# Rescheduling of the first modulation products and RMS reciprocals, and of the last Q tile's normalisation into the first attention head

A Trainium2 kernel in raw Bass, reviewed for correctness before it was run.

## The reference

~~~python
import jax, jax.numpy as jnp
from jax import lax
import numpy as np
D_MODEL = 1024
BATCH = 1
SEQ = 1024
DEPTH = 2
N_A_LAYERS = DEPTH // 2
N_B_LAYERS = DEPTH - N_A_LAYERS
CHUNK = 128
GMLP_WIDTH = 2 * D_MODEL
GMLP_GROUPS = 8
N_HEADS = 16
HEAD_DIM = D_MODEL // N_HEADS
D_FF = 4 * D_MODEL
Q_BLOCK = 128
MOD_INIT = 0.5
EPS = 1e-6
kernel_name = "yoco_gmlp_stickbreaking_hybrid"
def _rmsnorm(x, g):
    xf = x.astype(jnp.float32)
    y = xf * lax.rsqrt(jnp.mean(xf * xf, axis=-1, keepdims=True) + EPS)
    return (y * g.astype(jnp.float32)).astype(x.dtype)
def _modulate(h, shift, scale):
    return h * (1 + scale[:, None, :]) + shift[:, None, :]
def _gmlp_mixer(h, w_in, v_norm_g, w_s, b_s, w_out):
    B, S, _ = h.shape
    uv = jax.nn.gelu(h @ w_in, approximate=False)
    u, v = jnp.split(uv, 2, axis=-1)
    v = _rmsnorm(v, v_norm_g)
    n_chunks = S // CHUNK
    v = v.reshape(B, n_chunks, CHUNK, GMLP_GROUPS, GMLP_WIDTH // GMLP_GROUPS)
    w_causal = jnp.tril(w_s)
    z = jnp.einsum("gts,bnsgc->bntgc", w_causal, v) + b_s.T[None, None, :, :, None]
    z = z.reshape(B, S, GMLP_WIDTH)
    return (u * z) @ w_out
def _stick_breaking(q, k, v):
    S = q.shape[2]
    scale = HEAD_DIM ** -0.5
    outs = []
    for blk in range(S // Q_BLOCK):
        t0 = blk * Q_BLOCK
        n_keys = t0 + Q_BLOCK
        qb = q[:, :, t0:n_keys]
        kb = k[:, :, :n_keys]
        vb = v[:, :, :n_keys]
        z = jnp.einsum("bhtd,bhsd->bhts", qb, kb,
                       preferred_element_type=jnp.float32) * scale
        t_pos = t0 + jnp.arange(Q_BLOCK)[:, None]
        s_pos = jnp.arange(n_keys)[None, :]
        causal = s_pos < t_pos
        log_beta = jax.nn.log_sigmoid(z)
        log_keep = jnp.where(causal, jax.nn.log_sigmoid(-z), 0.0)
        between = lax.cumsum(log_keep, axis=3, reverse=True) - log_keep
        weights = jnp.where(causal, jnp.exp(log_beta + between), 0.0)
        outs.append(jnp.einsum("bhts,bhsd->bhtd", weights.astype(vb.dtype), vb))
    return jnp.concatenate(outs, axis=2)
def setup_inputs(seed: int = 0) -> dict:
    key = jax.random.key(seed)
    ks = jax.random.split(key, 20)
    D = D_MODEL
    W = GMLP_WIDTH
    def nrm(k, shape, s):
        return jax.random.normal(k, shape, jnp.float32) * s
    return {
        "x": nrm(ks[0], (BATCH, SEQ, D), 1.0),
        "c": nrm(ks[1], (BATCH, D), 1.0),
        "mod_w": nrm(ks[2], (DEPTH, D, 6 * D), MOD_INIT * D ** -0.5),
        "mod_b": nrm(ks[3], (DEPTH, 6 * D), 0.02),
        "norm_g": 1.0 + nrm(ks[4], (DEPTH, 2, D), 0.02),
        "mlp_w_up": nrm(ks[5], (DEPTH, D, D_FF), D ** -0.5),
        "mlp_w_down": nrm(ks[6], (DEPTH, D_FF, D), D_FF ** -0.5),
        "a_w_in": nrm(ks[7], (N_A_LAYERS, D, 2 * W), D ** -0.5),
        "a_v_norm_g": 1.0 + nrm(ks[8], (N_A_LAYERS, W), 0.02),
        "a_w_spatial": nrm(ks[9], (N_A_LAYERS, GMLP_GROUPS, CHUNK, CHUNK), CHUNK ** -0.5),
        "a_b_spatial": 1.0 + nrm(ks[10], (N_A_LAYERS, GMLP_GROUPS, CHUNK), 0.02),
        "a_w_out": nrm(ks[11], (N_A_LAYERS, W, D), W ** -0.5),
        "kv_mod_w": nrm(ks[12], (D, 2 * D), MOD_INIT * D ** -0.5),
        "kv_mod_b": nrm(ks[13], (2 * D,), 0.02),
        "kv_norm_g": 1.0 + nrm(ks[14], (D,), 0.02),
        "kv_w": nrm(ks[15], (D, 2 * D), D ** -0.5),
        "k_norm_g": 1.0 + nrm(ks[16], (HEAD_DIM,), 0.02),
        "b_w_q": nrm(ks[17], (N_B_LAYERS, D, D), D ** -0.5),
        "q_norm_g": 1.0 + nrm(ks[18], (N_B_LAYERS, HEAD_DIM), 0.02),
        "b_w_out": nrm(ks[19], (N_B_LAYERS, D, D), D ** -0.5),
    }
def reference(x, c, mod_w, mod_b, norm_g, mlp_w_up, mlp_w_down, a_w_in, a_v_norm_g,
              a_w_spatial, a_b_spatial, a_w_out, kv_mod_w, kv_mod_b, kv_norm_g, kv_w,
              k_norm_g, b_w_q, q_norm_g, b_w_out):
    B, S, D = x.shape
    k_shared = None
    v_shared = None
    for layer in range(DEPTH):
        mod = c @ mod_w[layer] + mod_b[layer]
        sh1, sc1, g1, sh2, sc2, g2 = jnp.split(mod, 6, axis=-1)
        h = _modulate(_rmsnorm(x, norm_g[layer, 0]), sh1, sc1)
        if layer < N_A_LAYERS:
            i = layer
            y = _gmlp_mixer(h, a_w_in[i], a_v_norm_g[i], a_w_spatial[i],
                            a_b_spatial[i], a_w_out[i])
        else:
            j = layer - N_A_LAYERS
            q = (h @ b_w_q[j]).reshape(B, S, N_HEADS, HEAD_DIM)
            q = _rmsnorm(q, q_norm_g[j]).transpose(0, 2, 1, 3)
            o = _stick_breaking(q, k_shared, v_shared)
            y = o.transpose(0, 2, 1, 3).reshape(B, S, D) @ b_w_out[j]
        x = x + g1[:, None, :] * y
        h = _modulate(_rmsnorm(x, norm_g[layer, 1]), sh2, sc2)
        y = jnp.square(jax.nn.relu(h @ mlp_w_up[layer])) @ mlp_w_down[layer]
        x = x + g2[:, None, :] * y
        if layer == N_A_LAYERS - 1:
            kv_shift, kv_scale = jnp.split(c @ kv_mod_w + kv_mod_b, 2, axis=-1)
            hk = _modulate(_rmsnorm(x, kv_norm_g), kv_shift, kv_scale)
            k_all, v_all = jnp.split(hk @ kv_w, 2, axis=-1)
            k_shared = _rmsnorm(k_all.reshape(B, S, N_HEADS, HEAD_DIM),
                                k_norm_g).transpose(0, 2, 1, 3)
            v_shared = v_all.reshape(B, S, N_HEADS, HEAD_DIM).transpose(0, 2, 1, 3)
    return x
_drawn_inputs = setup_inputs
def setup_inputs(seed=0):
    import zlib
    import numpy as np
    out = dict(_drawn_inputs(seed))
    spreads = {}
    factors = {'norm_g': 2.775,
     'a_v_norm_g': 8.0,
     'a_b_spatial': 7.583,
     'kv_mod_b': 6.496,
     'kv_norm_g': 8.0,
     'k_norm_g': 8.0,
     'q_norm_g': 8.0}
    for name, (base, spread) in spreads.items():
        noise = np.random.default_rng([zlib.crc32(name.encode()), seed]).standard_normal(out[name].shape)
        drawn = base * np.exp(spread * noise) if base else spread * noise
        out[name] = __import__('jax').numpy.asarray(drawn.astype(out[name].dtype))
    for name, factor in factors.items():
        out[name] = (out[name] * factor).astype(out[name].dtype)
    return out
~~~

## The kernel before

This version passed the check below.

Parts that the change does not touch are left out, as marked.

~~~python
import numpy as np
from contextlib import ExitStack
import concourse.bass as bass
from concourse import mybir
F32 = mybir.dt.float32
F32R = mybir.dt.float32r
ACT = mybir.ActivationFunctionType
ALU = mybir.AluOpType
AX = mybir.AxisListType
P = 128
D = 1024
S = 1024
KT = D // P
HALF = S // 2
W = 2 * D
GROUPS = 8
CHUNK = 128
NCHUNK = S // CHUNK
CT = W // P
FF = 4 * D
HEADS = 16
HD = D // HEADS
EPS = 1e-6
RING = 4
AHEAD = 3
T_V = 0
T_U = T_V + W // P
T_G = T_U + W // P
T_M0 = T_G + W // P
T_KV_V = T_M0 + 2 * (FF // P)
T_K = T_KV_V + D // P
T_Q = T_K + D // P
T_O = T_Q + D // P
T_M1 = T_O + D // P
TILES = T_M1 + 2 * (FF // P)
(SH1A, SC1A, G1A, SH2A, SC2A, G2A, SHKV, SCKV, SH1B, SC1B, G1B, SH2B, SC2B, G2B) = range(0, 14 * KT, KT)
MODS = 14 * KT
MOD_FIRST = 2 * KT
NORMS = ((SH1A, SC1A), (SH2A, SC2A), (SHKV, SCKV), (SH1B, SC1B), (SH2B, SC2B))
U_V = 0
U_SP = U_V + W // P // 2 * NCHUNK
U_U = U_SP + 2 * NCHUNK
U_G = U_U + W // P // 2 * NCHUNK
U_M0 = U_G + 4 + 3 * 12 + 8
U_KV_V = U_M0 + 8 * 12
U_K = U_KV_V + 4 * NCHUNK
U_Q = U_K + KT
U_O = U_Q + KT
# ... lines 49 to 73 left out
STRIP = [sum((KT - j) * P for j in range(b)) for b in range(KT + 1)]
STRIPS = [7, 6, 5, 4, 0, 1, 2, 3]
PIECES = [(k, part, min((KT - b) * P - part * HALF, HALF)) for k, b in enumerate(STRIPS)
          for part in range(1 if b >= 4 else 2)]
GROUP = [(g, j) for g in (1, 0) for j in range(KT - 1, 4 * g - 1, -1)]
STEPS = len(GROUP)
POOL_SHARES, DVE_SHARES = [0, 1, 2, 3, 4, 6], [5, 7]
# ... lines 81 to 105 left out
def build(nc, xT, cT, wt, modw, modb, ng, vg, qkg, spw, spb, out):
    with ExitStack() as ctx:
# ... lines 108 to 116 left out
        sem = {n: ctx.enter_context(nc.semaphore(n)) for n in sem_names}
# ... lines 118 to 120 left out
        KB = 1024
        RX, RB, RH, RR, RW, RC = 0, 32 * KB, 96 * KB, 160 * KB, 192 * KB, 200 * KB
        X = at("X", [P, KT, S], F32, RX)
        H_HI = at("H_HI", [P, KT, S], F32R, RH)
        H_LO = at("H_LO", [P, KT, S], F32R, RH + 32 * KB)
        W_HI = at("W_HI", [P, 8, RING * P], F32R, RR)
        W_LO = at("W_LO", [P, 8, RING * P], F32R, RR + 16 * KB)
        RAW = at("RAW", [P, 2, 1024], F32, RW)
        MODRAW = at("MODRAW", [P, 8, P], F32, RC)
# ... lines 130 to 134 left out
        MODACC = small("MODACC", 2 * P)
        ONES = small("ONES", P)
        MODV = small("MODV", MODS)
        MODB = small("MODB", MODS)
        NG = small("NG", 5 * KT)
        GS = small("GS", 5 * KT)
        QKG = small("QKG", 2)
        CC = small("CC", KT)
        BS = small("BS", GROUPS)
        IDENT = small("IDENT", P)
        EPSC = small("EPSC", 1)
        ROOT = small("ROOT", 3)
        SS = small("SS", KT)
        RSTDV = small("RSTDV", KT)
        assert co[0] <= 212800, co[0]
        RS = at("RS", [P, S], F32, RB + 12 * KB)
        TT = at("TT", [P, 4, HALF], F32, RB + 4 * KB)
        HF = at("HF", [P, 4, HALF], F32, RB + 16 * KB)
        SUMSQ = at("SUMSQ", [P, S], F32, RB)
        SQ = at("SQ", [P, 2, S], F32, RB + 24 * KB)
        V = at("V", [P, NCHUNK, W], F32, RB)
        UZ_HI = [at(f"UZ_HI{e}", [P, 4, S], F32R, RH + 32 * KB * e) for e in range(2)]
        UZ_LO = [at(f"UZ_LO{e}", [P, 4, S], F32R, RH + 32 * KB * e + 16 * KB) for e in range(2)]
        HID_HI = [at(f"HID_HI{e}", [P, 4, S], F32R, RB + 32 * KB * e) for e in range(2)]
        HID_LO = [at(f"HID_LO{e}", [P, 4, S], F32R, RB + 32 * KB * e + 16 * KB) for e in range(2)]
        MOD0 = at("MOD0", [P, MOD_FIRST, 8, P], F32, RH)
        WS_HI = at("WS_HI", [P, GROUPS, CHUNK], F32R, RX)
        WS_LO = at("WS_LO", [P, GROUPS, CHUNK], F32R, RX + 4 * KB)
        VC_HI = at("VC_HI", [P, 3, W // 2], F32R, RX + 8 * KB)
        VC_LO = at("VC_LO", [P, 3, W // 2], F32R, RX + 20 * KB)
        GBC = at("GBC", [P, W], F32, RX + 24 * KB)
        VSQ = at("VSQ", [P, 2, 2 * P], F32, RX + 8 * KB)
        VSS = at("VSS", [P, NCHUNK, W // P // 2], F32, RX + 10 * KB)
        WS_RAW = at("WS_RAW", [P, GROUPS, CHUNK], F32, RX + 16 * KB)
        KSQ = at("KSQ", [P, S], F32, RB + 32 * KB)
        KRAW = at("KRAW", [P, 2, S], F32, RB + 36 * KB)
        KN = at("KN", [P, S], F32, RB + 44 * KB)
        KOUT = at("KOUT", [P, 2, S], F32R, RB + 48 * KB)
        VST = at("VST", [P, 2, 4, 2 * HD], F32R, RB + 56 * KB)
        BLK = at("BLK", [P, P], F32, RB + 60 * KB)
        QK = at("QK", [P, 4, S], F32R, RX)
        A = at("A", [P, 2, STRIP[KT]], F32, RH)
        KEEP = at("KEEP", [P, 4, S + 8], F32, RH + 36 * KB)
        VH = at("VH", [P, 2, NCHUNK, 2 * HD], F32R, RH + 36 * KB + 4 * (S + 8) * 4)
        AT_HI = at("AT_HI", [P, 3, HALF], F32R, RX + 16 * KB)
        AT_LO = at("AT_LO", [P, 3, HALF], F32R, RX + 22 * KB)
        OSUM = at("OSUM", [P, HALF], F32, RX + 28 * KB)
        SUMSQ3 = at("SUMSQ3", [P, S], F32, RH)
        SQ3 = at("SQ3", [P, 2, S], F32, RH + 4 * KB)
        OT_HI = at("OT_HI", [P, KT, S], F32R, RB)
        OT_LO = at("OT_LO", [P, KT, S], F32R, RB + 32 * KB)
        PS = ctx.enter_context(nc.psum_tensor("PS", [P, 8, HALF], F32))
        STAT = PS[:, 4:6, :]
        MODPS = PS[:, 6, 0:MODS]
# ... lines 189 to 192 left out
        XD = nc.dram_tensor("x_scratch", [P, KT, S], F32).ap()
        VD = nc.dram_tensor("v_scratch", [HEADS, NCHUNK, P, 2 * HD], F32).ap()
        QKD = nc.dram_tensor("qk_scratch", [KT, P, 4, S], F32).ap()
# ... lines 196 to 207 left out
        def load_mod(sp, j):
            if j.i is not None or j.c >= 1:
                sp.wait_ge(sem["mod_red"], (j + MOD_FIRST).v)
            sp.dma_start(MODRAW[:], modw[(j + MOD_FIRST).v]).then_inc(sem["mod_in"], 16)
        def cut_hi(act, n):
            act.wait_ge(sem[f"raw_in{n % 2}"], ((n // 2) * 16 + 16).v)
            if n.i is not None or n.c >= RING:
                act.wait_ge(sem["acc_full"], read_before(n).v)
            act.activation(ring_view(W_HI, n), raw_view(n), ACT.Copy).then_inc(sem["w_hi"], 1)
        def cut_lo(dve, n):
            dve.wait_ge(sem["w_hi"], (n + 1).v)
            dve.tensor_tensor(ring_view(W_LO, n), raw_view(n), ring_view(W_HI, n).bitcast(F32),
                              ALU.subtract).then_inc(sem["w_lo"], 1)
        def mod_reduce(dve, j):
            dve.wait_ge(sem["mod_mul"], (j + 1).v)
            dve.wait_ge(sem["mod_mm"], (j + MOD_FIRST - 1).v)
            dve.tensor_reduce(MODACC[:, (j % 2) * P:(j % 2 + 1) * P], MODRAW[:].rearrange("p k c -> p c k"),
                              AX.X, ALU.add).then_inc(sem["mod_red"], 1)
# ... lines 226 to 232 left out
        def _(sp):
# ... lines 234 to 280 left out
            sp.wait_ge(sem["acc_free"], freed(U_M0 + 95))
            sp.dma_start(XD[:], X[:]).then_inc(sem["x_spilled"], 16)
            for u in range(4 * NCHUNK):
                pair, chunk = divmod(u, NCHUNK)
                if chunk in (1, 7):
                    load_raw(sp, Count(T_KV_V + 2 * pair + (chunk == 7) + 5))
                sp.wait_ge(sem["acc_free"], freed(U_KV_V + u))
                sp.dma_start(VD[4 * pair:4 * pair + 4, chunk].rearrange("h p d -> p h d"),
                             VST[:, chunk % 2, :, :].bitcast(F32)).then_inc(sem[f"vs_out{chunk % 2}"], 16)
            for kind, t0, c0 in ((1, T_K, 0), (0, T_Q, KT)):
                for j in range(KT):
                    load_raw(sp, Count(t0 + j + 5))
                    sp.wait_ge(sem["kq_lo"], c0 + j + 1)
                    sp.dma_start(QKD[j, :, 2 * kind:2 * kind + 2, :], KOUT[:].bitcast(F32)).then_inc(sem["kq_out"], 16)
                    if kind == 0 and j == 1:
                        sp.wait_ge(sem["kq_out"], 16 * (KT + 1))
                        sp.wait_ge(sem["x_spilled"], 16)
                        sp.wait_ge(sem["t_mul"], 16 * 4)
                        for par in range(2):
                            sp.dma_start(QK[64 * par:64 * par + 64, :, :].bitcast(F32),
                                         QKD[0, 64 * par:64 * par + 64]).then_inc(sem[f"qk_in{par}"], 16)
            sp.wait_ge(sem["kq_out"], 16 * 2 * KT)
            for b in range(2):
                sp.wait_ge(sem[f"vs_out{b}"], 16 * 2 * NCHUNK)
            def load_v(h, par):
                sp.dma_start(VH[:, par, :, :].bitcast(F32), VD[h.v].rearrange("c p d -> p c d")).then_inc(sem[f"v_in{par}"], 16)
            sp.wait_ge(sem["acc_full"], U_O)
            for par in range(2):
                load_v(Count(par), par)
            with sp.Fori(0, 7) as i:
                for par in range(2):
                    h = Count(par, 2, i)
                    sp.wait_ge(sem["z_full"], ((h + 1) * STEPS).v)
                    sp.dma_start(QK[64 * par:64 * par + 64, :, :].bitcast(F32), QKD[Count(1, 1, i).v, 64 * par:64 * par + 64]
                                 ).then_inc(sem[f"qk_in{par}"], 16)
                    sp.wait_ge(sem["av_done"], ((h + 1) * STEPS).v)
                    load_v(h + 2, par)
            sp.wait_ge(sem["z_full"], HEADS * STEPS)
# ... lines 319 to 333 left out
        def _(pool):
            pool.memset(ONES[:], 1.0).then_inc(sem["consts"], 1)
            pool.memset(EPSC[:], EPS).then_inc(sem["consts"], 1)
            pool.memset(IDENT[:], 0.0).then_inc(sem["ident_ok"], 1)
            pool.wait_ge(sem["ident_ok"], 1)
            pool.affine_select(out=IDENT[:], in_=IDENT[:], compare_op=ALU.not_equal, fill=1.0, base=0,
                               pattern=[[-1, P]], channel_multiplier=1).then_inc(sem["ident_ok"], 1)
            cb = CC[:].unsqueeze(2).to_broadcast([P, 8, P])
            pool.wait_ge(sem["small_in"], 80)
            for m in range(MOD_FIRST):
                if m % 5:
                    pool.wait_ge(sem[f"m0_in{m // 2}"], 16)
                    pool.tensor_tensor(MOD0[:, m], MOD0[:, m], cb, ALU.mult).then_inc(sem["m0_mul_pool"], 1)
            def mod_products(first, stop):
                with pool.Fori(first, stop) as i:
                    j = Count(0, 1, i)
                    pool.wait_ge(sem["mod_in"], ((j + 1) * 16).v)
                    pool.tensor_tensor(MODRAW[:], MODRAW[:], cb, ALU.mult).then_inc(sem["mod_mul"], 1)
            def scale_x(r, s):
                for i in range(16):
# ... lines 354 to 375 left out
            scale_x(3, 2)
            pool.wait_ge(sem["acc_full"], U_O)
            pool.memset(KEEP[:, :, 0:1], 1.0).then_inc(sem["ident_ok"], 1)
            def mask(h, par, k):
# ... lines 380 to 408 left out
        def _(act):
# ... lines 410 to 431 left out
            for k in range(KT):
                act.wait_ge(sem["xa_in" if k < 4 else "xb_in"], 16)
                if k >= 2:
                    act.wait_ge(sem["s_added"], k - 1)
# ... lines 436 to 441 left out
            def v_pair(i, j, last):
                n = Count(T_V + 2 * j, 4, i)
                cut_hi(act, n + AHEAD)
                for chunk in range(NCHUNK):
                    u = Count(8 * j + chunk, 16, i)
                    act.wait_ge(sem["acc_full"], (u + U_V + 1).v)
                    if chunk == 4:
                        act.wait_ge(sem["h_lo"], 16)
# ... lines 450 to 462 left out
            def sp_cut(u):
                place, half = u // 2, u % 2
                r = (place + 4) % 8
                if u >= 3:
                    act.wait_ge(sem["acc_full"], U_SP + u - 2)
                act.activation(VC_HI[:, u % 3, :], V[:, place, half * 1024:(half + 1) * 1024], ACT.Identity,
                               scale=RSTDV[:, r:r + 1]).then_inc(sem["sp_hi"], 1)
            sp_cut(0)
            sp_cut(1)
            for u in range(2 * NCHUNK):
                place, half = u // 2, u % 2
                if u + 2 < 2 * NCHUNK:
                    sp_cut(u + 2)
                act.wait_ge(sem["acc_full"], U_SP + u + 1)
                act.wait_ge(sem["sp_lo"], u + 1)
                for g in range(2):
# ... lines 479 to 483 left out
            with act.Fori(0, 4) as i:
                for j in range(2):
                    n = Count(T_U + 2 * j, 4, i)
                    cut_hi(act, n + AHEAD)
                    for chunk in range(NCHUNK):
                        u = Count(U_U + 8 * j + chunk, 16, i)
                        act.wait_ge(sem["acc_full"], (u + 1).v)
                        p = acc(u % 2)[:, 0, 0:2 * P]
                        act.activation(p, p, ACT.Gelu).then_inc(sem["u_gelu"], 1)
                    cut_hi(act, n + AHEAD + 1)
            def uz_cut(q, j):
                u = turn_unit(q, j)
                act.wait_ge(sem["acc_full"], u + 1)
                act.activation(UZ_HI[q % 2][:, j, :], flat(acc(u % 2)), ACT.Copy).then_inc(sem["uz_hi"], 1)
            for j in range(4):
# ... lines 499 to 545 left out
            for u in range(4 * NCHUNK):
                pair, chunk = divmod(u, NCHUNK)
                if chunk == 0:
                    cut_hi(act, Count(T_KV_V + 2 * pair + AHEAD))
                act.wait_ge(sem["acc_full"], U_KV_V + u + 1)
                if u >= 2:
                    act.wait_ge(sem[f"vs_out{u % 2}"], 16 * (u // 2))
                src = acc(u % 2)[:, 0, 0:2 * P].rearrange("p (h d) -> p h d", h=4)
                act.activation(VST[:, u % 2, :, 0:HD], src, ACT.Copy).then_inc(sem["vs_hi"], 1)
                if chunk == NCHUNK - 1:
                    cut_hi(act, Count(T_KV_V + 2 * pair + AHEAD + 1))
            def kq_square(c, u):
                act.wait_ge(sem["acc_full"], u + 1)
                if c:
                    act.wait_ge(sem["kq_full"], 2 * c)
                act.activation(KSQ[:], flat(acc(u % 2)), ACT.Square).then_inc(sem["kq_sq"], 1)
            def kq_rest(c):
                act.wait_ge(sem["kq_full"], 2 * c + 2)
                act.activation(STAT, STAT, ACT.Sqrt, bias=EPSC[:, 0:1], scale=1.0 / HD).then_inc(sem["kq_sqrt"], 1)
                act.wait_ge(sem["kq_norm"], c + 1)
                if c:
                    act.wait_ge(sem["kq_out"], 16 * c)
                act.activation(KOUT[:, 0, :], KN[:], ACT.Copy).then_inc(sem["kq_hi"], 1)
            def kq(c0, t0, u0):
                for j in range(KT):
                    if j:
                        kq_square(c0 + j - 1, u0 + j - 1)
                    cut_hi(act, Count(t0 + j + AHEAD))
                    if c0 + j:
                        kq_rest(c0 + j - 1)
                kq_square(c0 + KT - 1, u0 + KT - 1)
            kq(0, T_K, U_K)
            act.wait_ge(sem["mod_vec"], 9)
            act.wait_ge(sem["acc_full"], U_K + KT)
            modulate(3)
            kq(KT, T_Q, U_Q)
            kq_rest(2 * KT - 1)
            def sig(h, par, s, first):
                k, part, w = PIECES[s]
                n, b = h * STEPS + s, STRIPS[k]
                z = PS[:, s % 3, 0:w]
                act.wait_ge(sem["z_full"], (n + 1).v)
                if not first:
                    act.wait_ge(sem["at_full"], ((h - 1) * STEPS).v)
                c = STRIP[b] + part * HALF
                act.activation(A[:, par, c:c + w], z, ACT.Sigmoid, scale=HD ** -0.5).then_inc(sem["beta_ok"], 1)
# ... lines 592 to 611 left out
            def o_cut(h, par, g, pair):
# ... lines 613 to 615 left out
                act.activation(OT_HI[r, bass.ds(pair.v, 1), g * HALF:(g + 1) * HALF],
                               OSUM[r, :].unsqueeze(1), ACT.Copy).then_inc(sem["o_hi"], 1)
            def both(h1, p1, h2, p2, pair2, pair0, first1, first2):
                for s in range(STEPS):
                    if s < STEPS - 2 and h2 is not None:
# ... lines 621 to 624 left out
                        o_copy(h2 - 1, 1 - p2, 0, False)
                    if pair0 is not None and s == 2:
                        o_cut(h2 - 1, 1 - p2, 0, pair0)
                    if h2 is not None and s == 5:
                        o_copy(h2, p2, 1, first2)
                    if h2 is not None and s == 6:
                        o_cut(h2, p2, 1, pair2)
                    if h1 is not None:
                        sig(h1, p1, s, first1)
            act.wait_ge(sem["acc_full"], U_O)
            both(Count(0), 0, None, 0, None, None, True, False)
            both(Count(1), 1, Count(0), 0, Count(0), None, True, True)
            with act.Fori(0, 7) as i:
                both(Count(2, 2, i), 0, Count(1, 2, i), 1, Count(0, 1, i), Count(0, 1, i), False, False)
                both(Count(3, 2, i), 1, Count(2, 2, i), 0, Count(1, 1, i), Count(0, 1, i), False, False)
            both(None, 0, Count(HEADS - 1), 1, Count(KT - 1), Count(KT - 1), False, False)
            o_copy(Count(HEADS - 1), 1, 0, False)
            o_cut(Count(HEADS - 1), 1, 0, Count(KT - 1))
            for j in range(KT):
# ... lines 644 to 652 left out
        def _(dve):
            cb = CC[:].unsqueeze(2).to_broadcast([P, 8, P])
            dve.sem_inc(sem["acc_free"], 2)
            def reciprocal(s, q):
                dve.wait_ge(sem["rs_sqrt"], 2 * s + q // 2 + 1)
                c = (q % 2) * (HALF // 2)
                dve.reciprocal(RS[:, q * (HALF // 2):(q + 1) * (HALF // 2)], STAT[:, q // 2, c:c + HALF // 2]
                               ).then_inc(sem["rs_done"], 1)
            dve.wait_ge(sem["small_in"], 80)
            for m in range(MOD_FIRST):
                if m == 9:
                    for q in range(4):
                        reciprocal(0, q)
                    cut_lo(dve, Count(0))
                    cut_lo(dve, Count(1))
                if m % 5 == 0:
                    dve.wait_ge(sem[f"m0_in{m // 2}"], 16)
                    dve.tensor_tensor(MOD0[:, m], MOD0[:, m], cb, ALU.mult).then_inc(sem["m0_mul_dve"], 1)
                    dve.wait_ge(sem["m0_mul_dve"], m // 5 + 1)
                else:
                    dve.wait_ge(sem["m0_mul_pool"], m - m // 5)
                if m >= 2:
                    dve.wait_ge(sem["mod_mm"], m - 1)
                dve.tensor_reduce(MODACC[:, (m % 2) * P:(m % 2 + 1) * P], MOD0[:, m].rearrange("p k c -> p c k"),
                                  AX.X, ALU.add).then_inc(sem["mod_red"], 1)
            vec = [0]
            def mod_vectors(a, b, norms, made):
                dve.wait_ge(sem["mod_mm"], made)
                dve.tensor_tensor(MODV[:, a:b], MODPS[:, a:b], MODB[:, a:b], ALU.add).then_inc(sem["mod_vec"], 1)
                vec[0] += 1
# ... lines 683 to 690 left out
                dve.wait_ge(sem["sq_done"], 8 * s + k + 1)
                total, sq = (SUMSQ3, SQ3) if s == 3 else (SUMSQ, SQ)
                if k == 0:
                    dve.tensor_copy(total[:], sq[:, 0, :]).then_inc(sem["s_added"], 1)
                else:
                    dve.wait_ge(sem["s_added"], 8 * s + k - 1)
                    dve.tensor_tensor(total[:], total[:], sq[:, k % 2, :], ALU.add).then_inc(sem["s_added"], 1)
            def normalise(r, s, quarters):
                sh, _ = NORMS[r]
                for q in quarters[:2]:
                    reciprocal(s, q)
                dve.wait_ge(sem["mod_vec"], vec[0])
                def full(i):
                    k, b = i % 8, 16 * r + i
                    dve.wait_ge(sem["t_mul"], b + 1)
                    if b >= 4:
                        dve.wait_ge(sem["h_lo"], b - 3)
                    dve.tensor_scalar(HF[:, i % 4, :], TT[:, i % 4, :], GS[:, KT * r + k:KT * r + k + 1],
                                      MODV[:, sh + k:sh + k + 1], ALU.mult, ALU.add).then_inc(sem["hf_done"], 1)
                full(0)
                for i in range(16):
# ... lines 712 to 714 left out
                    if i + 1 < 16:
                        full(i + 1)
                    dve.wait_ge(sem["h_hi"], b + 1)
                    dve.wait_ge(sem["hf_done"], b + 1)
                    sl = slice(n * HALF, (n + 1) * HALF)
                    dve.tensor_tensor(H_LO[:, k, sl], HF[:, i % 4, :], H_HI[:, k, sl].bitcast(F32),
                                      ALU.subtract).then_inc(sem["h_lo"], 1)
            mod_vectors(0, MOD_FIRST, (0,), MOD_FIRST)
            cut_lo(dve, Count(2))
            normalise(0, 0, ())
            dve.wait_ge(sem["vg_in"], 16)
            with dve.Fori(0, 4) as i:
                for j in range(2):
                    n = Count(T_V + 2 * j, 4, i)
                    cut_lo(dve, n + AHEAD)
                    for chunk in range(NCHUNK):
                        u = Count(8 * j + chunk, 16, i)
                        cols = bass.ds((n * P).v, 2 * P)
                        v, sq = V[:, (chunk + 4) % 8, cols], VSQ[:, chunk % 2, :]
# ... lines 734 to 748 left out
            dve.wait_ge(sem["v_rms"], 1)
            dve.reciprocal(RSTDV[:], RSTDV[:]).then_inc(sem["v_rstd"], 1)
            dve.wait_ge(sem["v_rstd"], 1)
            def sp_cut(u):
# ... lines 753 to 759 left out
            for u in range(2 * NCHUNK):
                if u + 2 < 2 * NCHUNK:
                    sp_cut(u + 2)
                dve.wait_ge(sem["acc_full"], U_SP + u + 1)
                dve.wait_ge(sem["sp_lo"], u + 1)
                for g in range(2, 4):
# ... lines 766 to 784 left out
            def add_x(u, k, gate):
                dve.wait_ge(sem["acc_full"], (u + 1).v)
                dve.wait_ge(sem["acc_free"], freed(u - 1).v)
                dve.scalar_tensor_tensor(X[:, k, :], flat(acc(u % 2)), MODV[:, gate + k:gate + k + 1], X[:, k, :],
# ... lines 789 to 816 left out
            def up(n, hx, u, e, jm):
                for j in range(4):
                    p = acc((u + j) % 2)
                    cut_lo(dve, n + j + AHEAD)
                    if jm is not None:
                        mod_reduce(dve, jm + j)
                    dve.wait_ge(sem["acc_full"], (u + j + 1).v)
                    dve.tensor_scalar(p, p, 0.0, None, ALU.max).then_inc(sem["relu_done"], 1)
                    dve.wait_ge(sem["hid_hi"], ((hx + j) * 2 + 2).v)
# ... lines 826 to 865 left out
            def kq_copy(c, u):
                dve.wait_ge(sem["acc_full"], u + 1)
                dve.wait_ge(sem["kq_sq"], c + 1)
                dve.tensor_copy(KRAW[:, c % 2, :], flat(acc(u % 2))).then_inc(sem["acc_free"], 1)
            def kq_rest(c, u):
                dve.wait_ge(sem["kq_sqrt"], c + 1)
                if c:
                    dve.wait_ge(sem["kq_lo"], c)
                dve.reciprocal(KN[:], flat(STAT)).then_inc(sem["kq_rec"], 1)
                dve.wait_ge(sem["kq_rec"], c + 1)
                dve.wait_ge(sem["acc_free"], freed(u))
                g = QKG[:, 0:1] if c < KT else QKG[:, 1:2]
                dve.scalar_tensor_tensor(KN[:], KRAW[:, c % 2, :], g, KN[:], ALU.mult, ALU.mult
                                         ).then_inc(sem["kq_norm"], 1)
                dve.wait_ge(sem["kq_hi"], c + 1)
                dve.tensor_tensor(KOUT[:, 1, :], KN[:], KOUT[:, 0, :].bitcast(F32), ALU.subtract
                                  ).then_inc(sem["kq_lo"], 1)
            def kq(c0, t0, u0):
                for j in range(KT):
                    if j:
                        kq_copy(c0 + j - 1, u0 + j - 1)
                    cut_lo(dve, Count(t0 + j + AHEAD))
                    if c0 + j:
                        kq_rest(c0 + j - 1, u0 + j - 1)
                kq_copy(c0 + KT - 1, u0 + KT - 1)
            kq(0, T_K, U_K)
            normalise(3, 2, ())
            kq(KT, T_Q, U_Q)
            kq_rest(2 * KT - 1, U_Q + KT - 1)
            def stick(h, par, k):
                n, b = h * KT + k, STRIPS[k]
                w = (KT - b) * P
                last = max(i for i, piece in enumerate(PIECES) if piece[0] == k)
                dve.wait_ge(sem["masked"], (n + 1).v)
                if b < 4:
                    dve.wait_ge(sem["keep_ok"], (h * STEPS + last + 1).v)
                keep = KEEP[:, k % 4, 1:1 + w]
                dve.tensor_tensor_scan(keep, keep, keep, 1.0, ALU.mult, ALU.min).then_inc(sem["scanned"], 1)
# ... lines 904 to 920 left out
            def o_cut(h, par, g, pair):
# ... lines 922 to 925 left out
                dve.tensor_tensor(OT_LO[o], OSUM[r, :].unsqueeze(1), OT_HI[o].bitcast(F32), ALU.subtract
                                  ).then_inc(sem["o_lo"], 1)
            def both(h1, p1, h2, p2, pair2, pair0):
                for s in range(STEPS):
                    if s < STEPS - 2 and h2 is not None:
# ... lines 931 to 936 left out
                        o_cut(h2 - 1, 1 - p2, 0, pair0)
                    if h2 is not None and s == 5:
                        o_add(h2, p2, 1)
                    if h2 is not None and s == 6:
                        o_cut(h2, p2, 1, pair2)
                    if s == 0 and h2 is not None:
                        stick(h2, p2, KT - 1)
                    if s and h1 is not None and PIECES[s][1] == 0:
                        stick(h1, p1, PIECES[s][0] - 1)
            both(Count(0), 0, None, 0, None, None)
            both(Count(1), 1, Count(0), 0, Count(0), None)
            with dve.Fori(0, 7) as i:
                both(Count(2, 2, i), 0, Count(1, 2, i), 1, Count(0, 1, i), Count(0, 1, i))
                both(Count(3, 2, i), 1, Count(2, 2, i), 0, Count(1, 1, i), Count(0, 1, i))
            both(None, 0, Count(HEADS - 1), 1, Count(KT - 1), Count(KT - 1))
            o_add(Count(HEADS - 1), 1, 0)
            o_cut(Count(HEADS - 1), 1, 0, Count(KT - 1))
            dve.wait_ge(sem["x_back"], 32)
            for j in range(8):
# ... lines 956 to 964 left out
        def _(pe):
# ... lines 966 to 975 left out
            def wide_unit(n, u, m_hi, m_lo, piece=None, between=None):
# ... lines 977 to 979 left out
                for half in range(2):
# ... lines 981 to 986 left out
                    if half == 0 and between is not None:
                        between()
                mm.then_inc(sem["acc_full"], 1)
            def first_units(n, u, piece):
                for half in range(2):
                    sl = slice(half * HALF, (half + 1) * HALF)
                    for t in range(2):
# ... lines 994 to 1002 left out
                        if half == 1:
                            mm.then_inc(sem["acc_full"], 1)
            def narrow_units(n, u, m_hi, m_lo, ready=None):
                s = n % RING
                pe.wait_ge(sem["w_lo"], (n + 1).v)
                for m in range(2):
                    slot = (u + m) % 2
                    pe.wait_ge(sem["acc_free"], freed(u + m - 2).v)
                    for half in range(2):
                        sl = slice(half * HALF, (half + 1) * HALF)
                        for k in range(4):
                            if ready is not None and m == 0 and half == 0:
                                ready(k)
                            mm = three(PS[:, 2 * slot + half, :], W_HI[:, 2 * k + m, s * P:(s + 1) * P],
                                       W_LO[:, 2 * k + m, s * P:(s + 1) * P], m_hi[:, k, sl], m_lo[:, k, sl],
                                       k == 0, k == 3)
                    mm.then_inc(sem["acc_full"], 1)
            def token_unit(n, chunk, slot, piece=None):
                s, sl, dst = n % RING, slice(chunk * CHUNK, (chunk + 1) * CHUNK), PS[:, 2 * slot, 0:2 * P]
                for k in range(8):
# ... lines 1023 to 1027 left out
                    mm = pe.matmul(dst, H_HI[:, k, sl], lo, start=False, stop=(k == 7))
                mm.then_inc(sem["acc_full"], 1)
            pe.wait_ge(sem["consts"], 1)
            def sum_tile(k):
                pe.wait_ge(sem["sq_done"], k + 1)
                for n in range(2):
                    mm = pe.matmul(STAT[:, n, :], ONES[:], SQ[:, k % 2, n * HALF:(n + 1) * HALF],
                                   start=(k == 0), stop=(k == KT - 1))
                    if k == KT - 1:
                        mm.then_inc(sem["stat_full"], 1)
                if k < KT - 1:
                    mm.then_inc(sem["s_added"], 1)
            for m in range(MOD_FIRST):
                mod_mm(pe, Count(m - MOD_FIRST))
                if m in (1, 3):
                    for k in range(2 * m - 2, 2 * m + 2):
                        sum_tile(k)
            with pe.Fori(0, 4) as i:
                for j in range(2):
                    n = Count(T_V + 2 * j, 4, i)
                    pe.wait_ge(sem["w_lo"], (n + 2).v)
                    for chunk in range(NCHUNK):
                        u = Count(8 * j + chunk, 16, i)
                        pe.wait_ge(sem["v_gelu"], (u + 1).v)
                        token_unit(n, chunk, u % 2, 0 if j == 0 and chunk in (0, 4) else None)
                    mod_mm(pe, n - T_V)
                    mod_mm(pe, n - T_V + 1)
            for u in range(2 * NCHUNK):
# ... lines 1056 to 1063 left out
                for g in range(4):
                    sl = slice(g * 2 * P, (g + 1) * 2 * P)
                    dst = PS[:, 2 * (u % 2) + g // 2, (g % 2) * 2 * P:(g % 2 + 1) * 2 * P]
                    mm = three(dst, WS_HI[:, 4 * half + g, :], WS_LO[:, 4 * half + g, :], VC_HI[:, u % 3, sl],
                               VC_LO[:, u % 3, sl], True, True)
                mm.then_inc(sem["acc_full"], 1)
            pe.wait_ge(sem["sp_z"], 2 * NCHUNK)
            pe.wait_ge(sem["sp_zd"], 2 * NCHUNK)
# ... lines 1072 to 1081 left out
            def uz_turn(q, j):
                u = turn_unit(q, j)
                pe.wait_ge(sem["acc_free"], freed(u - 2))
                for chunk in range(NCHUNK):
                    c = (4 * q + j) * P
                    mm = pe.transpose(PS[:, 2 * (u % 2) + chunk // 4, (chunk % 4) * P:(chunk % 4 + 1) * P],
                                      V[:, (chunk + 4) % 8, c:c + P], IDENT[:])
                mm.then_inc(sem["acc_full"], 1)
            pe.wait_ge(sem["acc_free"], freed(U_G - 1))
            pe.wait_ge(sem["ident_ok"], 2)
            for j in range(4):
                uz_turn(0, j)
            for q in range(4):
                for j in range(4):
                    n = Count(T_G + 4 * q + j)
                    narrow_units(n, Count(gate_unit(q, j)), UZ_HI[q % 2], UZ_LO[q % 2],
                                 (lambda k: pe.wait_ge(sem["acc_free"], freed(turn_unit(q, k)))) if j == 0 else None)
                    if q < 3:
                        uz_turn(q + 1, j)
# ... lines 1101 to 1138 left out
            def head_sums(c):
                pe.wait_ge(sem["kq_sq"], c + 1)
                pe.wait_ge(sem["consts"], 5)
                if c:
                    pe.wait_ge(sem["kq_rec"], c)
                for n in range(2):
                    pe.matmul(STAT[:, n, :], BLK[:], KSQ[:, n * HALF:(n + 1) * HALF], start=True, stop=True
                              ).then_inc(sem["kq_full"], 1)
            def kq(c0, t0, u0, piece):
                for j in range(KT):
                    wide_unit(Count(t0 + j), Count(u0 + j), H_HI, H_LO, piece if j == 0 else None,
# ... lines 1150 to 1166 left out
            def turn(h, par, s, first):
                g, j = GROUP[s]
                n = h * STEPS + s
                if j == KT - 1:
                    made = [shared(h, 3)] if g else [shared(h, 6), shared(h, 7)]
                    for name, count in made:
                        pe.wait_ge(sem[name], count.v)
                if not (first and s < 3):
                    pe.wait_ge(sem["at_lo"], (n - 2).v)
                for b in range(min(j - 4 * g + 1, 4)):
                    t = 4 * g + b
                    c = STRIP[t] + (j - t) * P
                    mm = pe.transpose(PS[:, 3 + s % 3, b * P:(b + 1) * P], A[:, par, c:c + P], IDENT[:])
                mm.then_inc(sem["at_full"], 1)
            def weigh(h, par, s, first):
                g, j = GROUP[s]
                n = h * STEPS + s
                w = min(j - 4 * g + 1, 4) * P
                if s == 0:
                    pe.wait_ge(sem[f"v_in{par}"], ((h // 2) * 16 + 16).v)
                if j == KT - 1 and not first:
                    pe.wait_ge(sem["o_sum"], (h * 2 - g).v)
# ... lines 1189 to 1191 left out
                pe.matmul(dst, VH[:, par, j, :], AT_LO[:, s % 3, 0:w], start=False, stop=(j == 4 * g)
                          ).then_inc(sem["av_done"], 1)
            def both(h1, p1, h2, p2, first1, first2):
                for s in range(STEPS):
                    if s < STEPS - 2 and h2 is not None:
# ... lines 1197 to 1201 left out
                    if h2 is not None:
                        weigh(h2, p2, s, first2)
            pe.wait_ge(sem["acc_free"], freed(U_O - 1))
            pe.wait_ge(sem["ident_ok"], 3)
            both(Count(0), 0, None, 0, True, False)
# ... lines 1207 to 1230 left out
def kernel(x, c, mod_w, mod_b, norm_g, mlp_w_up, mlp_w_down, a_w_in, a_v_norm_g, a_w_spatial, a_b_spatial,
# ... lines 1232 to 1257 left out
    aps = [nc.dram_tensor(f"in_{n}", a.shape, mybir.dt.from_np(a.dtype), kind="ExternalInput").ap()
           for n, a in arrays.items()]
    out = nc.dram_tensor("out_x", (P, KT, S), F32, kind="ExternalOutput").ap()
# ... lines 1261 to 1265 left out
~~~

## The change

The change shortens two serial stretches. At the start, Pool takes 14 of the 16 first modulation products, the statistic matmuls are spread over PE's modulation loop, and the reciprocals and first weight cuts are spread over DVE's. At the start of attention, the last Q tile's reciprocal, scaling and cut move into head 0's pass at step 9. The first two V loads are issued before that tile is stored, and PE gains a wait before it reuses the statistic banks.

~~~diff
--- before.py
+++ after.py
@@ -286,11 +286,20 @@
                     load_raw(sp, Count(T_KV_V + 2 * pair + (chunk == 7) + 5))
                 sp.wait_ge(sem["acc_free"], freed(U_KV_V + u))
                 sp.dma_start(VD[4 * pair:4 * pair + 4, chunk].rearrange("h p d -> p h d"),
                              VST[:, chunk % 2, :, :].bitcast(F32)).then_inc(sem[f"vs_out{chunk % 2}"], 16)
+            def load_v(h, par):
+                sp.dma_start(VH[:, par, :, :].bitcast(F32), VD[h.v].rearrange("c p d -> p c d")
+                             ).then_inc(sem[f"v_in{par}"], 16)
             for kind, t0, c0 in ((1, T_K, 0), (0, T_Q, KT)):
                 for j in range(KT):
                     load_raw(sp, Count(t0 + j + 5))
+                    if c0 + j == 2 * KT - 1:
+                        for b in range(2):
+                            sp.wait_ge(sem[f"vs_out{b}"], 16 * 2 * NCHUNK)
+                        sp.wait_ge(sem["acc_full"], U_O)
+                        for par in range(2):
+                            load_v(Count(par), par)
                     sp.wait_ge(sem["kq_lo"], c0 + j + 1)
                     sp.dma_start(QKD[j, :, 2 * kind:2 * kind + 2, :], KOUT[:].bitcast(F32)).then_inc(sem["kq_out"], 16)
                     if kind == 0 and j == 1:
                         sp.wait_ge(sem["kq_out"], 16 * (KT + 1))
@@ -299,15 +308,8 @@
                         for par in range(2):
                             sp.dma_start(QK[64 * par:64 * par + 64, :, :].bitcast(F32),
                                          QKD[0, 64 * par:64 * par + 64]).then_inc(sem[f"qk_in{par}"], 16)
             sp.wait_ge(sem["kq_out"], 16 * 2 * KT)
-            for b in range(2):
-                sp.wait_ge(sem[f"vs_out{b}"], 16 * 2 * NCHUNK)
-            def load_v(h, par):
-                sp.dma_start(VH[:, par, :, :].bitcast(F32), VD[h.v].rearrange("c p d -> p c d")).then_inc(sem[f"v_in{par}"], 16)
-            sp.wait_ge(sem["acc_full"], U_O)
-            for par in range(2):
-                load_v(Count(par), par)
             with sp.Fori(0, 7) as i:
                 for par in range(2):
                     h = Count(par, 2, i)
                     sp.wait_ge(sem["z_full"], ((h + 1) * STEPS).v)
@@ -340,9 +342,9 @@
                                pattern=[[-1, P]], channel_multiplier=1).then_inc(sem["ident_ok"], 1)
             cb = CC[:].unsqueeze(2).to_broadcast([P, 8, P])
             pool.wait_ge(sem["small_in"], 80)
             for m in range(MOD_FIRST):
-                if m % 5:
+                if m not in (0, MOD_FIRST - 1):
                     pool.wait_ge(sem[f"m0_in{m // 2}"], 16)
                     pool.tensor_tensor(MOD0[:, m], MOD0[:, m], cb, ALU.mult).then_inc(sem["m0_mul_pool"], 1)
             def mod_products(first, stop):
                 with pool.Fori(first, stop) as i:
@@ -558,11 +560,12 @@
                 act.wait_ge(sem["acc_full"], u + 1)
                 if c:
                     act.wait_ge(sem["kq_full"], 2 * c)
                 act.activation(KSQ[:], flat(acc(u % 2)), ACT.Square).then_inc(sem["kq_sq"], 1)
-            def kq_rest(c):
+            def kq_root(c):
                 act.wait_ge(sem["kq_full"], 2 * c + 2)
                 act.activation(STAT, STAT, ACT.Sqrt, bias=EPSC[:, 0:1], scale=1.0 / HD).then_inc(sem["kq_sqrt"], 1)
+            def kq_hi(c):
                 act.wait_ge(sem["kq_norm"], c + 1)
                 if c:
                     act.wait_ge(sem["kq_out"], 16 * c)
                 act.activation(KOUT[:, 0, :], KN[:], ACT.Copy).then_inc(sem["kq_hi"], 1)
@@ -571,16 +574,17 @@
                     if j:
                         kq_square(c0 + j - 1, u0 + j - 1)
                     cut_hi(act, Count(t0 + j + AHEAD))
                     if c0 + j:
-                        kq_rest(c0 + j - 1)
+                        kq_root(c0 + j - 1)
+                        kq_hi(c0 + j - 1)
                 kq_square(c0 + KT - 1, u0 + KT - 1)
             kq(0, T_K, U_K)
             act.wait_ge(sem["mod_vec"], 9)
             act.wait_ge(sem["acc_full"], U_K + KT)
             modulate(3)
             kq(KT, T_Q, U_Q)
-            kq_rest(2 * KT - 1)
+            kq_root(2 * KT - 1)
             def sig(h, par, s, first):
                 k, part, w = PIECES[s]
                 n, b = h * STEPS + s, STRIPS[k]
                 z = PS[:, s % 3, 0:w]
@@ -630,8 +634,10 @@
                     if h2 is not None and s == 6:
                         o_cut(h2, p2, 1, pair2)
                     if h1 is not None:
                         sig(h1, p1, s, first1)
+                    if h2 is None and s == 9:
+                        kq_hi(2 * KT - 1)
             act.wait_ge(sem["acc_full"], U_O)
             both(Count(0), 0, None, 0, None, None, True, False)
             both(Count(1), 1, Count(0), 0, Count(0), None, True, True)
             with act.Fori(0, 7) as i:
@@ -659,19 +665,18 @@
                 dve.reciprocal(RS[:, q * (HALF // 2):(q + 1) * (HALF // 2)], STAT[:, q // 2, c:c + HALF // 2]
                                ).then_inc(sem["rs_done"], 1)
             dve.wait_ge(sem["small_in"], 80)
             for m in range(MOD_FIRST):
-                if m == 9:
-                    for q in range(4):
-                        reciprocal(0, q)
-                    cut_lo(dve, Count(0))
-                    cut_lo(dve, Count(1))
-                if m % 5 == 0:
+                if m in (9, 10):
+                    reciprocal(0, m - 9)
+                if m in (11, 12):
+                    cut_lo(dve, Count(m - 11))
+                if m in (0, MOD_FIRST - 1):
                     dve.wait_ge(sem[f"m0_in{m // 2}"], 16)
                     dve.tensor_tensor(MOD0[:, m], MOD0[:, m], cb, ALU.mult).then_inc(sem["m0_mul_dve"], 1)
-                    dve.wait_ge(sem["m0_mul_dve"], m // 5 + 1)
+                    dve.wait_ge(sem["m0_mul_dve"], 1 if m == 0 else 2)
                 else:
-                    dve.wait_ge(sem["m0_mul_pool"], m - m // 5)
+                    dve.wait_ge(sem["m0_mul_pool"], m)
                 if m >= 2:
                     dve.wait_ge(sem["mod_mm"], m - 1)
                 dve.tensor_reduce(MODACC[:, (m % 2) * P:(m % 2 + 1) * P], MOD0[:, m].rearrange("p k c -> p c k"),
                                   AX.X, ALU.add).then_inc(sem["mod_red"], 1)
@@ -696,10 +701,11 @@
                     dve.wait_ge(sem["s_added"], 8 * s + k - 1)
                     dve.tensor_tensor(total[:], total[:], sq[:, k % 2, :], ALU.add).then_inc(sem["s_added"], 1)
             def normalise(r, s, quarters):
                 sh, _ = NORMS[r]
-                for q in quarters[:2]:
-                    reciprocal(s, q)
+                if r:
+                    for q in quarters[:2]:
+                        reciprocal(s, q)
                 dve.wait_ge(sem["mod_vec"], vec[0])
                 def full(i):
                     k, b = i % 8, 16 * r + i
                     dve.wait_ge(sem["t_mul"], b + 1)
@@ -720,9 +726,9 @@
                     dve.tensor_tensor(H_LO[:, k, sl], HF[:, i % 4, :], H_HI[:, k, sl].bitcast(F32),
                                       ALU.subtract).then_inc(sem["h_lo"], 1)
             mod_vectors(0, MOD_FIRST, (0,), MOD_FIRST)
             cut_lo(dve, Count(2))
-            normalise(0, 0, ())
+            normalise(0, 0, range(4))
             dve.wait_ge(sem["vg_in"], 16)
             with dve.Fori(0, 4) as i:
                 for j in range(2):
                     n = Count(T_V + 2 * j, 4, i)
@@ -890,9 +896,8 @@
                 kq_copy(c0 + KT - 1, u0 + KT - 1)
             kq(0, T_K, U_K)
             normalise(3, 2, ())
             kq(KT, T_Q, U_Q)
-            kq_rest(2 * KT - 1, U_Q + KT - 1)
             def stick(h, par, k):
                 n, b = h * KT + k, STRIPS[k]
                 w = (KT - b) * P
                 last = max(i for i, piece in enumerate(PIECES) if piece[0] == k)
@@ -942,8 +947,10 @@
                     if s == 0 and h2 is not None:
                         stick(h2, p2, KT - 1)
                     if s and h1 is not None and PIECES[s][1] == 0:
                         stick(h1, p1, PIECES[s][0] - 1)
+                    if h2 is None and s == 9:
+                        kq_rest(2 * KT - 1, U_Q + KT - 1)
             both(Count(0), 0, None, 0, None, None)
             both(Count(1), 1, Count(0), 0, Count(0), None)
             with dve.Fori(0, 7) as i:
                 both(Count(2, 2, i), 0, Count(1, 2, i), 1, Count(0, 1, i), Count(0, 1, i))
@@ -1038,11 +1045,10 @@
                 if k < KT - 1:
                     mm.then_inc(sem["s_added"], 1)
             for m in range(MOD_FIRST):
                 mod_mm(pe, Count(m - MOD_FIRST))
-                if m in (1, 3):
-                    for k in range(2 * m - 2, 2 * m + 2):
-                        sum_tile(k)
+                for k in {1: (0, 1), 2: (2,), 3: (3, 4, 5), 4: (6,), 5: (7,)}.get(m, ()):
+                    sum_tile(k)
             with pe.Fori(0, 4) as i:
                 for j in range(2):
                     n = Count(T_V + 2 * j, 4, i)
                     pe.wait_ge(sem["w_lo"], (n + 2).v)
@@ -1172,8 +1178,10 @@
                     for name, count in made:
                         pe.wait_ge(sem[name], count.v)
                 if not (first and s < 3):
                     pe.wait_ge(sem["at_lo"], (n - 2).v)
+                elif s == 1:
+                    pe.wait_ge(sem["kq_rec"], 2 * KT)
                 for b in range(min(j - 4 * g + 1, 4)):
                     t = 4 * g + b
                     c = STRIP[t] + (j - t) * P
                     mm = pe.transpose(PS[:, 3 + s % 3, b * P:(b + 1) * P], A[:, par, c:c + P], IDENT[:])
~~~

## The check

The check is the build for the chip, then a run in the instruction-level simulator with its race detector on. The run must end, and the outputs must be finite and agree with the reference within bounds. The ways it can end:

A. it passes
B. a data race: two accesses to the same memory (SBUF, PSUM or DRAM) that nothing orders, a PSUM bank conflict among them
C. a semaphore race: a wait that different increments can meet, or an increment or clear that is not ordered with a wait and can change what the wait sees
D. deadlock or hang: instructions wait on each other for ever, whether the build finds the cycle, the simulator stops, or the run times out
E. NaN or inf turns up in an output or on the way
F. wrong values: finite, but they differ from the reference by more than the check allows
G. a read of memory that was never written or still holds another tile's data, or an access out of bounds
H. the build refuses the kernel: no space, an operand or instruction that the hardware rules do not allow, or a check of the builder such as low-precision accumulation
I. the chip stops the program with an error

## The review, before the run

**Statistic banks against attention transposes (most delicate).** `STAT` is PSUM banks 4 and 5. `turn` writes bank `3 + s % 3`, so step 0 takes bank 3, step 1 bank 4 and step 2 bank 5. DVE used to finish `kq_rest(15)` before any `stick`, so the wait on `shared(h, 3)` covered the banks. With `kq_rest` at s == 9, it no longer does.
- The new `pe.wait_ge(sem["kq_rec"], 2 * KT)` replaces that cover. `kq_rec` rises once per tile, so 16 means the last reciprocal has read both banks.
- ACT's in-place Sqrt is ordered through `kq_sqrt`. Step 2 follows step 1 on PE, and step 0 does not touch `STAT`. Bank 3 is covered by `freed(U_O - 1)`.

**Cycle through step 9.**
- DVE's `kq_rest(15)` needs `kq_sqrt` 16, which comes from `kq_root(15)` before attention. It then waits for `kq_hi` 16.
- ACT raises that after `sig` step 9, needing `kq_norm` 16 and `kq_out` 240. The fifteenth store is issued before SP's new waits.
- By s = 9 DVE has run `stick` only up to k = 5, whose pieces are steps 6 and 7. ACT has passed both.
- Strip k = 6 reuses `KEEP` slot 2, freed by the share of k = 2, which was scanned at DVE's s = 3.
- The visible lookahead (`s < STEPS - 2`) puts head 0's first two transposes at steps 10 and 11, after z step 9. The body is left out, so this is inferred. No cycle results.
- `h2 is None` holds only in the first `both`, so the tail runs once per engine.

**Late use of KN, KRAW and KOUT.** They lie at RB+36..56 KB, under `OT_LO` pairs 1 to 5.
- The first `OT_LO` write is pair 0, in the second `both` at s == 6. It covers `KSQ`, whose last reader PE is ordered through `kq_full` and `kq_sqrt`.
- ACT's read of `KN` is closed by DVE's wait on `kq_hi`.
- The last `KOUT` store is closed by `sp.wait_ge(sem["kq_out"], 16 * 2 * KT)`, still ahead of every later QK load. Pairs 4 and 5 of `OT_LO` depend on those loads.

**V loads.** VH lies inside `H_LO`; `acc_full` at `U_O` still precedes both loads. `vs_out` at 256 per buffer covers 16 stores each, so VD is complete. SP waits for nothing there that depends on the last `kq_lo`. Each `v_in{par}` has one load in flight.

**First products.** Pool handles m = 1..14, so after product m the count is m, as DVE waits. DVE handles 0 and 15, with counts 1 and 2. `MOD0` is overwritten by H only after all 16 reductions, through `mod_mm` and `mod_vec`.

**Statistic tiles.** The dictionary issues k = 0..7 once each, in order; start and stop flags and the seven `s_added` increments are unchanged. ACT's squares need only tile k-2. DVE first waits for the root at m = 9, after PE's m = 5.

**Reciprocals.** Quarters 0 and 1 run at m = 9 and 10. `if r:` prevents a repeat, and quarters 2 and 3 fall to the left-out loop part of `normalise`. `rs_done` then reaches 4, as before. Pool's second half must wait for 4; that wait is left out, but the split by `quarters[:2]` is the path other norms use.

**Weight cuts.** `cut_lo` 0 and 1 move to m = 11 and 12. This could hang only if SP waited for `w_lo` before issuing the `MOD0` pair for m = 10 and 11. Those loads target their own space and need no wait.

**Numerics.** The arithmetic and its operands are unchanged; only the engine for m = 5 and 10 and the order differ.

Least trust: the step-9 handshake together with the `kq_rec` wait, then the left-out startup DMA order.

A 0.90, B 0.03, C 0.01, D 0.04, E 0.003, F 0.01, G 0.004, H 0.002, I 0.001.

Forecast: A

## The result

The version passed the check.

## Which parts matter

Each of these was run through the same check:

- the change without its part at lines 634 to 701 (from `act.wait_ge(sem["acc_full"], U_O)`) of the kernel before: failed with a data race ("RaceCondition: Single-core race (core 0) / READ(MOD0_84) without proper synchronization with prior op WRITE(MOD0_84) which is Pool instruction #14, but this READ is only synchronized with Pool instructions through #13. / Prior Instruction I-1090 :  PL TensorTensor wait:S[m0_in2]>=16 out=[dt.float32@MOD0_84_set+5120:[[16384, 128], [1, 1024]]] in=[dt.float32@MOD0_84_set+5120:[[16384, 128], [1, 1024]], dt.float32@CC_63_set:[[8, 128], [1, 8], [0, 128]]] op=AluOpType.mult  update:S[m0_mul_pool]++1")

## Why

The change holds because each piece of moved work is still ordered by counts and waits, some new or changed and some kept. One run with a part left out shows this for the modulation products. The rest is read from the code and from the full version's pass.

**First modulation products.** Pool now multiplies every m except 0 and 15 (`if m not in (0, MOD_FIRST - 1):`). `m0_mul_pool` therefore equals m after product m, for m = 1 to 14, and DVE waits for that with `dve.wait_ge(sem["m0_mul_pool"], m)`. DVE does 0 and 15 itself, with `m0_mul_dve` counts 1 and 2.

The run without lines 634 to 701 kept Pool's new split but left DVE with the old one, `if m % 5 == 0`. The message gives Pool's write an offset of 5120. A product holds 8 × 128 = 1024 elements, so this is m = 5, and `m0_in2` is indeed `m // 2` for m = 5.

DVE's latest wait on `m0_mul_pool` was at m = 4, for `m - m // 5` = 4. At m = 5 it waits only for the load and reads the product to multiply it again. Pool's write is unordered with that read, hence the race. Without a race the product would carry `cb` twice (not run). Taking the new loop but keeping the wait `m - m // 5` would leave Pool's product 5 uncovered in the same way (not run).

**Statistic banks.** `STAT` is banks 4 and 5, and `turn` writes bank `3 + s % 3`. The last reciprocal now runs at DVE's step 9. `pe.wait_ge(sem["kq_rec"], 2 * KT)` stands before step 1's write to bank 4, and PE's order covers step 2 and bank 5. `kq_rec` rises once per tile, so 16 is the last tile. Dropping this wait would leave no visible order between DVE's read and the transposes (not run).

**Step 9 handshake.** ACT issues `kq_root(2 * KT - 1)` before attention and `kq_hi(2 * KT - 1)` after `sig` of step 9. DVE's `kq_rest` at step 9 waits for `kq_sqrt`, raises `kq_norm`, then waits for `kq_hi`. ACT waits for `kq_norm` and for `kq_out` 240, which the first fifteen stores supply. DVE's earlier `stick` calls reach only k = 5, whose last piece is step 7, so they need nothing from ACT beyond what it has already issued. Moving ACT's half behind an ACT wait on DVE work that follows `kq_rest` would close a cycle (not run).

**Late tile buffers.** `KOUT` lies under `OT_LO` pairs 4 and 5. `sp.wait_ge(sem["kq_out"], 16 * 2 * KT)` still precedes every later QK load that those pairs depend on.

**V loads.** `VH` lies inside `H_LO`. Both loads still follow `sp.wait_ge(sem["acc_full"], U_O)` and the two `vs_out` waits, and SP issues them before it waits for the last `kq_lo`.

**Reciprocals.** For r = 0, `if r:` skips quarters 0 and 1, which now run at m = 9 and 10. By then DVE has passed `mod_mm` 7, so PE is past its last `sum_tile` at m = 5.

The left-out run stopped at its first race, in startup. It says nothing about the step-9 lines it also removed. No run isolates the `kq_rec` wait, the V loads or the statistic-tile spread. Where `turn` is called and where `normalise` takes quarters 2 and 3 lie in lines left out.

## On a chip

The pass says nothing about speed: moving products to Pool and reciprocals between reductions pays only if timing on the chip agrees, and nothing shown measures it. The Trainium skill's page "PSUM — Partial Sum Buffer" says that two engines in one bank and quadrant at once raise an error on the chip, so banks 4 and 5 rest on the `kq_rec` wait there too.

## The review in hindsight

The forecast was right. The step that carried it was to ask, for each moved operation, what its old place had ordered. The review saw that `kq_rest` before any `stick` had protected `STAT`, and then closed the gap with "`kq_rec` rises once per tile, so 16 means the last reciprocal has read both banks."

The count that the left-out run bears out at m = 4 and 5 is also there: "Pool handles m = 1..14, so after product m the count is m, as DVE waits." Restoring DVE's old side broke that correspondence at m = 5, one of the two products the review named as changing engine.

The review put least trust in the step-9 handshake and the `kq_rec` wait. No run tested either alone, so that ranking is neither confirmed nor refuted. Its view of where head 0's transposes fall was marked as inferred, rightly, because that body is left out.

## What to carry to other kernels

When work is divided anew between two engines, check both loops' conditions and the consumer's wait formula together, index by index. Here the new Pool split with the old DVE loop raced at m = 5, the first index whose owner had changed. When an operation moves later, list what its old position ordered, the PSUM banks it reads among them, and find the new wait for each.
